# A change to a kernel

A Trainium2 kernel in Tile for eight cores. Each change is traced through the code before it is run; then its result is given, and at the end why.

## The inputs

From the reference program:

~~~python
D_MODEL = 1024
BATCH = 1
SEQ = 512
DEPTH = 2
GLA_HEADS = 4
GLA_DK = D_MODEL // (4 * GLA_HEADS)
GLA_DV = D_MODEL // (2 * GLA_HEADS)
GLA_GATE_RANK = 16
GLA_GATE_TEMP = 16.0
GLA_CHUNK = 64
MOBA_HEADS = 8
MOBA_DH = D_MODEL // (2 * MOBA_HEADS)
MOBA_BLOCK = 256
MOBA_TOPK = 3
MOBA_QCHUNK = 32
CONV_CH = D_MODEL // 2
CONV_K = 3
POOL_CH = D_MODEL // 2
POOL_WINDOWS = (2, 4, 8, 16)
POOL_GROUP = POOL_CH // len(POOL_WINDOWS)
D_FF = 4 * D_MODEL
EPS = 1e-6
GLA_QK = GLA_HEADS * GLA_DK
GLA_V = GLA_HEADS * GLA_DV
MOBA_W = MOBA_HEADS * MOBA_DH
EVEN_SPLITS = (GLA_QK, GLA_QK, GLA_V, GLA_V, GLA_GATE_RANK, MOBA_W, MOBA_W, MOBA_W)
EVEN_IN = sum(EVEN_SPLITS)
ODD_SPLITS = (CONV_CH, CONV_CH, CONV_CH, POOL_CH)
ODD_IN = sum(ODD_SPLITS)
N_EVEN = (DEPTH + 1) // 2
N_ODD = DEPTH // 2
kernel_name = "hybrid_gla_moba_conv_pool_trunk"
_drawn_inputs = setup_float32
def setup_float32(seed: int = 0) -> dict:
    key = jax.random.key(0)
    ks = jax.random.split(key, 16)
    f32 = jnp.float32
    def nrm(k, shape, fan_in):
        return jax.random.normal(k, shape, f32) * (fan_in ** -0.5)
    def gain(k, shape):
        return 1.0 + 0.02 * jax.random.normal(k, shape, f32)
    return {
        "x": jax.random.normal(ks[0], (BATCH, SEQ, D_MODEL), f32),
        "norm_mix": gain(ks[1], (DEPTH, D_MODEL)),
        "norm_mlp": gain(ks[2], (DEPTH, D_MODEL)),
        "w_o": nrm(ks[3], (DEPTH, D_MODEL, D_MODEL), D_MODEL),
        "w1": nrm(ks[4], (DEPTH, D_MODEL, D_FF), D_MODEL),
        "w2": nrm(ks[5], (DEPTH, D_FF, D_MODEL), D_FF),
        "even_w_in": nrm(ks[6], (N_EVEN, D_MODEL, EVEN_IN), D_MODEL),
        "gla_w_gate2": nrm(ks[7], (N_EVEN, GLA_GATE_RANK, GLA_QK), GLA_GATE_RANK),
        "gla_b_gate": 0.1 * jax.random.normal(ks[8], (N_EVEN, GLA_QK), f32),
        "gla_out_norm": gain(ks[9], (N_EVEN, GLA_DV)),
        "moba_q_norm": gain(ks[10], (N_EVEN, MOBA_DH)),
        "moba_k_norm": gain(ks[11], (N_EVEN, MOBA_DH)),
        "odd_w_in": nrm(ks[12], (N_ODD, D_MODEL, ODD_IN), D_MODEL),
        "conv_w": nrm(ks[13], (N_ODD, CONV_K, CONV_CH), CONV_K),
        "pool_w": nrm(ks[14], (N_ODD, len(POOL_WINDOWS), POOL_GROUP, POOL_GROUP), POOL_GROUP),
        "pool_scale": gain(ks[15], (N_ODD, POOL_CH)),
    }
def setup_float32(seed=0):
    import zlib
    import numpy as np
    out = dict(_drawn_inputs(seed))
    spreads = {}
    factors = {'gla_b_gate': 2.681,
     'gla_out_norm': 13.836,
     'moba_q_norm': 8.0,
     'moba_k_norm': 8.0,
     'pool_scale': 26.186,
     'norm_mlp': 4.692}
    for name, (base, spread) in spreads.items():
        noise = np.random.default_rng([zlib.crc32(name.encode()), seed]).standard_normal(out[name].shape)
        drawn = base * np.exp(spread * noise) if base else spread * noise
        out[name] = jnp.asarray(drawn.astype(out[name].dtype))
    for name, factor in factors.items():
        out[name] = (out[name] * factor).astype(out[name].dtype)
    return out
def setup_inputs():
    return {k: jnp.asarray(v).astype(jnp.bfloat16) for k, v in setup_float32(0).items()}
~~~

## The kernel

This version passes the check below. Parts that the changes do not touch are left out, as marked.

~~~python
import contextlib
import numpy as np
import concourse.bass as bass
from concourse import mybir
AF = mybir.ActivationFunctionType
OP = mybir.AluOpType
BF = mybir.dt.bfloat16
F32 = mybir.dt.float32
AX = mybir.AxisListType
CORES8 = ("core_a", "core_b", "hbm")
G = [list(range(8))]
NEG = -1.0e30
EPS = 1e-6
NT = 512
def input_shard_spec():
    return {
        "w1": (None, None, CORES8),
        "w2": (None, CORES8, None),
        "gla_out_norm": (None, "hbm"),
        "gla_b_gate": (None, ("core_a", "core_b")),
        "gla_w_gate2": (None, None, ("core_a", "core_b")),
    }
# ... lines 23 to 38 left out
def kernel(tc, ins, outs):
    nc = tc.nc
    act = nc.scalar.activation
    ve = nc.vector
    te = nc.tensor
# ... lines 44 to 48 left out
    with tc.sbuf_pool(name="sb", bufs=1) as sb, tc.psum_pool(name="ps", bufs=8) as pp:
        cur = [sb]
        def S(shape, dt, name):
            return cur[0].tile(shape, dt, name=name)
        def windows(t, n):
            a = t[:]
            return bass.AP(a.tensor, a.offset, [list(a.ap[0]), [64 * n, 8], [1, 80 * n]])
        def P(name, dt=F32, n=None):
            return pp.tile([128, n or (512 if dt == F32 else 1024)], dt, name=name, tag="p")
        wo0 = S([128, 8, 1024], BF, "wo0")
        w1s = [S([128, 8, 512], BF, f"w1_{l}") for l in range(2)]
        w2s = [S([128, 4, 1024], BF, f"w2_{l}") for l in range(2)]
# ... lines 61 to 63 left out
        par = S([128, 48], F32, "par")
# ... lines 65 to 67 left out
        ident = S([128, 128], BF, "ident")
        ones = S([128, 128], BF, "ones")
        sel = S([128, 4, 64], BF, "sel")
        epsb = S([128, 1], F32, "epsb")
        oneb = S([128, 1], F32, "oneb")
        xoT = S([128, 8, 80], BF, "xoT")
        msg = S([128, 528], BF, "msg")
        oall = S([128, 8, 80], BF, "oall")
        es = contextlib.ExitStack()
        early = es.enter_context(tc.sbuf_pool(name="early", bufs=1))
        cur[0] = early
        x_d = ins["x"][0]
# ... lines 80 to 88 left out
        wA = S([128, 8, 128], BF, "wA")
        wB = S([128, 8, 128], BF, "wB")
        wC = S([128, 8, 80], BF, "wC")
        wV = S([128, 8, 192], BF, "wV")
        def wslice(dst, off):
            nc.sync.dma_start(out=dst, in_=wd[:, :, bass.ds(off, 64)])
        nc.sync.dma_start(out=wC[:, :, 64:80], in_=wd[:, :, 1536:1552])
# ... lines 96 to 148 left out
        resetm = S([128, 4, 128], F32, "resetm")
        nc.gpsimd.memset(resetm[:], 1.0)
        nc.gpsimd.memset(resetm[:, :, 0:1], 0.0)
        V = S([128, 4, 256], BF, "V")
        nc.gpsimd.memset(V[:, :, 0:64], 1.0)
        nc.gpsimd.memset(sel[:], 0.0)
        nc.gpsimd.tensor_copy(band[:], band_f[:])
        idv = ident[:, :].rearrange("p (r q) -> p q r", q=16)
        selr = S([128, 16], F32, "selr")
        cdiag = sb.tile([128, 12, 128], BF, name="cdiag")
        nc.gpsimd.memset(qh[64:67, :], 1.0)
        nc.gpsimd.memset(qh[64:65, :], 0.0)
        wod = ins["w_o"][0]
        for h in range(2):
            for a in range(2):
                nc.sync.dma_start(out=wo0[h * 64:(h + 1) * 64, a * 4:(a + 1) * 4, :],
                                  in_=wod[h * 512 + a * 256:h * 512 + (a + 1) * 256, :].rearrange("(r p) c -> p r c", p=64))
        def load_up(l, ks, gate=None):
            w1d = ins["w1"][l].rearrange("(k p) c -> p k c", p=128)
            for a in ks:
                held(nc.sync.dma_start(out=w1s[l][:, 2 * a:2 * a + 2, :], in_=w1d[:, 2 * a:2 * a + 2, :]), gate)
        def load_down(l, ks, gate=None):
            w2d = ins["w2"][l].rearrange("(k p) c -> p k c", p=128)
            for a in ks:
                held(nc.sync.dma_start(out=w2s[l][:, a:a + 1, :], in_=w2d[:, a:a + 1, :]), gate)
        def held(dma, gate):
            if gate is not None:
                tc.add_manual_dep(dma.ins, gate.ins.name,
                                  mybir.DependencyInfo(mybir.DependencyClass.Sync, mybir.DependencyReason.SCHED_ONLY),
                                  reason="hold bulk load")
        load_up(0, range(4))
        load_down(0, range(4))
        load_up(1, (0, 1))
        def load_win1(ks, gate=None):
            for k in ks:
                held(nc.sync.dma_start(out=win1[:, k, :], in_=ins["odd_w_in"][0, k * 128:(k + 1) * 128, :]), gate)
        def load_wo1(ks, gate):
            for k in ks:
                held(nc.sync.dma_start(out=wo1[:, k, :], in_=ins["w_o"][1, k * 128:(k + 1) * 128, :]), gate)
        def load_half(k, h, gate):
            held(nc.sync.dma_start(out=win1[:, k, h * 1024:(h + 1) * 1024],
                                   in_=ins["odd_w_in"][0, k * 128:(k + 1) * 128, h * 1024:(h + 1) * 1024]), gate)
        ET = mybir.EngineType
        H, L = slice(64, 128), slice(0, 64)
# ... lines 193 to 198 left out
        rst = S([128, 4], F32, "rst")
# ... lines 200 to 204 left out
        cMr = S([128, 4, 128], F32, "cMr")
        ms = contextlib.ExitStack()
        ms.enter_context(tc.manual_schedule(engines={ET.PE, ET.Activation, ET.DVE}))
# ... lines 208 to 211 left out
        def ssum(i):
            act(out=junk[i % 2][:], in_=xt[i][:], func=AF.Square, accum_out=ssq[:, i:i + 1])
        def xtr(i, split):
# ... lines 215 to 220 left out
            if split < 8:
# ... lines 222 to 224 left out
                for k in range(split, 8):
                    act(out=xT[:, k, t], in_=p2[:, k * 128:(k + 1) * 128], func=AF.Copy, scale=g0[:, k:k + 1])
        def proj(pt, w, m, h, ks=range(8)):
            t = slice(h * 256, (h + 1) * 256)
            for k in ks:
                te.matmul(pt[0:m, t], w[:, k, :], xT[:, k, t], start=(k == 0), stop=(k == 7))
# ... lines 231 to 244 left out
        pC, prb, pA, pZ, pB, pn = P("pC"), P("prb"), P("pA"), P("pZ"), P("pB"), P("pn")
# ... lines 246 to 250 left out
        ls = S([128, NT], F32, "ls")
        zz = S([128, NT], F32, "zz")
        ra = zz
# ... lines 254 to 257 left out
        silu = S([64, NT], F32, "silu")
# ... lines 259 to 261 left out
        bcf = bc[:].rearrange("p n c -> p (n c)")
        qg = S([128, NT], BF, "qg")
        kg = S([128, NT], BF, "kg")
        proj(pC, wC, 80, 0)
        te.transpose(pcp[:, 80:84], rowsB[:], ident[0:4, 0:4])
        for i in range(4):
            te.matmul(prb[0:80, i * 128:(i + 1) * 128], rstb[:, i:i + 1].broadcast_to([128, 80]), ident[:],
                      start=True, stop=True)
        ve.tensor_copy(parB[:], pcp[:, 80:84])
        proj(pC, wC, 80, 1)
        act(out=rb[:], in_=prb[0:80, :], func=AF.Copy)
        proj(pA, wA, 128, 0)
        ve.tensor_tensor(out=glr[64:80, :], in0=pC[64:80, :], in1=rb[64:80, :], op=OP.mult)
        ve.tensor_tensor(out=zz[L, :], in0=pC[L, :], in1=rb[L, :], op=OP.mult)
        proj(pA, wA, 128, 1, range(4))
        te.matmul(pZ[H, :], wg[64:80, :], glr[64:80, :], start=True, stop=True)
        proj(pA, wA, 128, 1, range(4, 8))
        act(out=ab[H, :], in_=pZ[H, :], func=AF.Abs, bias=parB[H, 0:1])
        act(out=ab[L, :], in_=zz[L, :], func=AF.Abs)
        ve.tensor_scalar(out=zz[H, :], in0=pZ[H, :], scalar1=parB[H, 0:1], scalar2=None, op0=OP.add)
        ve.tensor_scalar(out=qn[:], in0=parB[L, 1:2], scalar1=0.125, scalar2=None, op0=OP.mult)
        act(out=ab[:], in_=ab[:], func=AF.Exp, scale=-1.0)
        act(out=sqq[:], in_=pA[L, :], func=AF.Square)
        act(out=ab[:], in_=ab[:], func=AF.Ln, bias=oneb[:])
        ve.tensor_copy(kh[64:67, :], ali_f[64:67, :])
        ve.scalar_tensor_tensor(out=ls[:], in0=zz[:], scalar=0.0, in1=ab[:], op0=OP.min, op1=OP.subtract)
        lsn = ls[H, :].rearrange("p (n c) -> p n c", n=4)
        ve.tensor_copy(fd[H, :], lsn[:, 1:4, 0])
        ve.tensor_reduce(out=lsn[:, :, 0], in_=lsn[:, :, 1:64], op=OP.add, axis=AX.X, negate=True)
        ve.tensor_tensor_scan(out=bcf[H, :], data0=resetm[H].rearrange("p n c -> p (n c)"), data1=ls[H, :], initial=0.0,
                              op0=OP.mult, op1=OP.add)
# ... lines 293 to 299 left out
        pv = [P("pv0"), P("pv1")]
        def vproj(i, ks=range(8)):
            for k in ks:
                te.matmul(pv[i // 2][:, (i % 2) * 192:(i % 2 + 1) * 192], xT[:, k, i * 128:(i + 1) * 128], wV[:, k, :],
                          start=(k == 0), stop=(k == 7))
        def vcopy(i):
            o = (i % 2) * 192
            act(out=V[:, i, 64:256], in_=pv[i // 2][:, o:o + 192], func=AF.Copy, scale=rst[:, i:i + 1])
        vproj(0, range(6))
        te.matmul(pn[H, :], ones[L, 0:64], sqk[:], start=False, stop=True, skip_group_check=True)
        vproj(0, range(6, 8))
        for i in range(1, 4):
            vproj(i)
        act(out=rs[:], in_=pn[:], func=AF.Ln, scale=1.0 / 64)
        act(out=silu[:], in_=ls[L, :], func=AF.Exp)
        act(out=rs[:], in_=rs[:], func=AF.Exp, scale=-0.5)
        nc.gpsimd.tensor_tensor(out=silu[:], in0=silu[:], in1=ra[L, :], op=OP.mult)
        ve.scalar_tensor_tensor(out=kh[L, :], in0=pB[L, :], scalar=parB[L, 2:3], in1=rs[H, :], op0=OP.mult, op1=OP.mult)
        ve.tensor_tensor(out=fd[H, :], in0=fd[H, :], in1=bc[H, 1:4, 0], op=OP.subtract)
        ve.scalar_tensor_tensor(out=qh[L, :], in0=pA[L, :], scalar=qn[:], in1=rs[L, :], op0=OP.mult, op1=OP.mult)
        ve.tensor_tensor(out=ff[H, :], in0=bc[H, 0:3, 127], in1=fd[H, :], op=OP.add)
        act(out=ek[H, :], in_=bcf[H, :], func=AF.Exp, scale=-1.0 / 16)
        act(out=eq[H, :], in_=bcf[H, :], func=AF.Exp, scale=1.0 / 16)
        for i in range(4):
            vcopy(i)
        s1c, s1b = P("s1c"), P("s1b")
        pkT = P("pkT", BF)
        s1a, pAt = P("s1a"), P("pAt")
        s1 = {0: (s1b, 384), 1: (s1c, 0), 2: (s1b, 0), 3: (s1a, 0)}
        at = S([128, 4, 128], BF, "at")
        kT = S([128, 3, 64], BF, "kT")
        nm_ = S([128, 4], BF, "negm")
        pm = P("pm")
# ... lines 333 to 338 left out
        ve.tensor_tensor(out=kg[H, :], in0=pB[H, :], in1=ek[H, :], op=OP.mult)
# ... lines 340 to 342 left out
        def negmax(i):
            pt, o = s1[i]
            with nc.allow_low_precision(reason="softmax max rounded to bf16 is used for both numerator and sum"):
                ve.tensor_reduce(out=nm_[:, i:i + 1], in_=pt[:, o:o + (i + 1) * 128], op=OP.max, axis=AX.X, negate=True)
        def rowmax(a, b):
            for i in range(a, b):
                te.matmul(pm[64:65, i * 128:(i + 1) * 128], nm_[:, i:i + 1], ident[:], start=True, stop=True)
            act(out=qh[64:65, a * 128:b * 128], in_=pm[64:65, a * 128:b * 128], func=AF.Copy)
        s2a, s2b, s2c = P("s2a"), P("s2b"), P("s2c")
        s2 = {0: (s2a, 0), 1: (s2a, 128), 2: (s2b, 0), 3: (s2c, 0)}
        pT = S([128, 4, 512], BF, "pT")
        def score2(i):
            pt, o = s2[i]
            q0 = slice(i * 128, (i + 1) * 128)
            for kt in range(i + 1):
                te.matmul(pt[:, o + kt * 128:o + (kt + 1) * 128], kh[K67, kt * 128:(kt + 1) * 128], qh[K67, q0],
                          start=(kt == 0 and i != 1), stop=False, skip_group_check=True)
            n = (i + 1) * 128
            te.matmul(pt[:, o + i * 128:o + n], ident[:], mL[:], start=False, stop=True, skip_group_check=True)
            act(out=pT[:, i, 0:n], in_=pt[:, o:o + n], func=AF.Exp)
        pO = P("pO")
        def pvm(i):
            for kt in range(i + 1):
                te.matmul(pO[:, i * 128:(i + 1) * 128], V[:, kt, 0:128], pT[:, i, kt * 128:(kt + 1) * 128],
                          start=(kt == 0), stop=(kt == i))
        U = S([128, 3, 128], BF, "U")
# ... lines 369 to 371 left out
        negmax(0)
        negmax(1)
        ve.scalar_tensor_tensor(out=qg[H, :], in0=pA[H, :], scalar=0.125, in1=eq[H, :], op0=OP.mult, op1=OP.mult)
        rowmax(0, 2)
        negmax(2)
        negmax(3)
        for i in range(4):
            t = slice(i * 128, (i + 1) * 128)
            te.matmul(pAt[:, t], kg[H, t], qg[H, t], start=True, stop=True)
        score2(0)
        score2(1)
        ve.tensor_tensor(out=kT[:], in0=pkT[:, 0:192].rearrange("p (a b) -> p a b", a=3),
                         in1=rst[:, 0:3].unsqueeze(2).broadcast_to([128, 3, 64]), op=OP.mult)
        ve.tensor_tensor(out=at[:], in0=pAt[:].rearrange("p (n c) -> p n c", n=4), in1=cMr[:], op=OP.mult)
        rowmax(2, 4)
        for n in range(3):
            te.matmul(pS[H, n * 128:(n + 1) * 128], kT[:, n, :], V[:, n, 128:256], start=True, stop=True)
        score2(2)
        score2(3)
        ve.tensor_scalar(out=W0[H, :], in0=pS[H, 0:128], scalar1=ff[H, 0:1], scalar2=None, op0=OP.mult)
        ve.tensor_tensor(out=W1[H, :], in0=W0[H, :], in1=pS[H, 128:256], op=OP.add)
        act(out=U[H, 0, :], in_=W0[H, :], func=AF.Copy)
        ve.scalar_tensor_tensor(out=W2[H, :], in0=W1[H, :], scalar=ff[H, 1:2], in1=pS[H, 256:384], op0=OP.mult, op1=OP.add)
        ve.tensor_scalar(out=U[H, 1, :], in0=W1[H, :], scalar1=ff[H, 1:2], scalar2=None, op0=OP.mult)
        ve.tensor_scalar(out=U[H, 2, :], in0=W2[H, :], scalar1=ff[H, 2:3], scalar2=None, op0=OP.mult)
        pvm(0)
        pvm(1)
        pG = P("pG")
        pvm(2)
        for i in range(4):
            t = slice(i * 128, (i + 1) * 128)
            te.matmul(pG[:, t], V[:, i, 128:256], at[:, i, :], start=(i == 0), stop=(i == 0), skip_group_check=True)
        pvm(3)
        for i in range(1, 4):
            t = slice(i * 128, (i + 1) * 128)
            te.matmul(pG[:, t], U[H, i - 1, :], qg[H, t], start=False, stop=True, skip_group_check=True)
        og2 = S([128, NT], BF, "og2")
        rD = S([128, NT], F32, "rD")
        rg = S([64, NT], F32, "rg")
        act(out=rD[L, :], in_=pO[L, :], func=AF.Ln)
        act(out=og2[:], in_=pG[:], func=AF.Square)
        pN = P("pN")
        for i in range(4):
            te.matmul(pN[L, i * 128:(i + 1) * 128], e128[:, i:i + 1].broadcast_to([128, 64]), ident[:], start=(i == 0), stop=False,
                      skip_group_check=True)
        te.matmul(pN[L, :], ones[:, 0:64], og2[:], start=False, stop=True, skip_group_check=True)
        act(out=rD[H, :], in_=rD[L, :], func=AF.Exp, scale=-1.0)
        ve.tensor_tensor(out=msgm[H], in0=v8(pO[H, :]), in1=v8(rD[H, :]), op=OP.mult)
        ve.tensor_tensor(out=silu[:], in0=pG[L, :], in1=silu[:], op=OP.mult)
        act(out=rg[:], in_=pN[L, :], func=AF.Ln, scale=1.0 / 128)
        act(out=rg[:], in_=rg[:], func=AF.Exp, scale=-0.5)
        sent = ve.scalar_tensor_tensor(out=msgm[L], in0=v8(rg[:]), scalar=parB[L, 3:4], in1=v8(silu[:]),
                                       op0=OP.mult, op1=OP.mult)
        pxo = P("pxo", BF)
# ... lines 426 to 431 left out
        te.transpose(ppar[:, 0:48], rows[:], ident[0:48, 0:48])
        ve.tensor_copy(par[:], ppar[:, 0:48])
        ve.tensor_reduce(out=selr[:], in_=idv, op=OP.add, axis=AX.X)
        for i in range(4):
            ve.tensor_copy(sel[:, i, :].rearrange("p (q i) -> p q i", i=4)[:, :, i], selr[:])
        for n in range(12):
            nc.gpsimd.tensor_scalar(out=cdiag[:, n, :], in0=ident[:], scalar1=col(32 + n), scalar2=None, op0=OP.mult)
        ms.close()
        load_half(0, 0, sent)
        load_half(0, 1, sent)
        load_half(1, 0, sent)
        with tc.collective(replica_groups=G, shared_outs=[oall[:]], sems=1) as cc:
            (rs_,) = cc.sems
            inc = cc.remote_dma_broadcast_einops(oall[:], windows(msg, 1), remote_sem=rs_, rearrange="R p S f -> S p R f")
            cc.wait_inc(rs_, inc, acquire=[oall[:]])
        es.close()
        late = es.enter_context(tc.sbuf_pool(name="late", bufs=1, reuse_waits="tile"))
        cur[0] = late
        def proj_part(l, a, po, oin, wo, T, ks, k0):
            for b in range(2):
                m = a * 2 + b
                for k in ks:
                    te.matmul(po[:, b * T:(b + 1) * T], wo[:, k, m * 128:(m + 1) * 128], oin[:, k, :],
                              start=(k == k0 and b == 0), stop=(k == (3 if k0 else 7)), skip_group_check=True)
        def out_proj(l, oin, wo, xres, T, xnew, gath):
            sq = S([128, 8, T], BF, f"sqm{l}")
            hg = [S([128, 2, 64], BF, f"hg{l}_{a}") for a in range(4)]
            po_ = [P(f"po{l}_{a}") for a in range(4)]
            pms = P(f"pms{l}")
            if l:
                for a in range(2):
                    proj_part(l, a, po_[a], oin, wo, T, (4, 5, 6, 7), 4)
            with tc.collective(replica_groups=G, shared_outs=[g[:] for g in gath], sems=4) as cc:
                incs = []
                for a in range(4):
                    po = po_[a]
                    proj_part(l, a, po, oin, wo, T, (0, 1, 2, 3) if l and a < 2 else ((4, 5, 6, 7, 0, 1, 2, 3) if l else range(8)), 4 if l else 0)
                    pv = po[:, 0:2 * T].rearrange("p (b t) -> p b t", b=2)
                    ve.tensor_tensor(out=xnew[:, 2 * a:2 * a + 2, :], in0=pv, in1=xres[:, 2 * a:2 * a + 2, :], op=OP.add)
                    gg = par[:, 16 + 8 * l + 2 * a:16 + 8 * l + 2 * a + 2].unsqueeze(2).broadcast_to([128, 2, 64])
                    last = ve.tensor_tensor(out=hg[a][:], in0=xnew[:, 2 * a:2 * a + 2, T - 64:T], in1=gg, op=OP.mult)
                    incs.append(cc.remote_dma_broadcast_einops(gath[a][:], hg[a][:], remote_sem=cc.sems[a],
                                                               repeat="R p b t -> S p R b t"))
                    act(out=sq[:, 2 * a:2 * a + 2, :], in_=xnew[:, 2 * a:2 * a + 2, :], func=AF.Square)
                for a in range(4):
                    cc.wait_inc(cc.sems[a], incs[a], acquire=[gath[a][:]])
            return sq, pms, last
        def mlp_up(l, gath, hook=None):
            aT = late.tile([128, 4, NT], BF, name=f"aT{l}", tag="aT", bufs=1)
            pa = [P(f"pa{l}_{f}") for f in range(4)]
            for a in range(4):
                for f in range(4):
                    for b in range(2):
                        k = a * 2 + b
                        mm = te.matmul(pa[f][:].rearrange("p (r t) -> p r t", r=8), w1s[l][:, k, f * 128:(f + 1) * 128],
                                       gath[a][:, :, b, :], start=(k == 0), stop=(k == 7))
                if hook:
                    hook(a, mm)
            for f in range(4):
                t = late.tile([128, NT], F32, name=f"relu{l}_{f}", tag="relu", bufs=2)
                act(out=t[:], in_=pa[f][:], func=AF.Relu)
                ve.tensor_tensor(out=aT[:, f, :], in0=t[:], in1=t[:], op=OP.mult)
            return aT
        ms2 = contextlib.ExitStack()
        ms2.enter_context(tc.manual_schedule(engines={ET.PE, ET.Activation, ET.DVE}))
        T0 = 80
        xm0 = S([128, 8, T0], F32, "xm0")
        ga0 = [late.tile([128, 8, 2, 64], BF, name=f"ga0_{a}", tag=f"ga{a}", bufs=1) for a in range(4)]
        sq0, pms0, hg_last = out_proj(0, oall, wo0, xoT, T0, xm0, ga0)
        load_half(1, 1, hg_last)
        load_win1([2, 3, 4, 5, 6], hg_last)
        load_half(7, 0, hg_last)
        r2b = S([128, T0], F32, "r2b")
        def hook0(a, mm):
            if a == 0:
                for k in range(8):
                    te.matmul(pms0[:, 0:T0], ones[:], sq0[:, k, :], start=(k == 0), stop=(k == 7))
                act(out=r2b[:], in_=pms0[:, 0:T0], func=AF.Ln, scale=1.0 / 1024, bias=epsb[:])
                act(out=r2b[:], in_=r2b[:], func=AF.Exp, scale=-1.0)
# ... lines 511 to 516 left out
        pmo = [late.tile([128, 1056], BF, name=f"pmo{a}", tag=f"pm{a}", bufs=1) for a in range(4)]
# ... lines 518 to 520 left out
        r2bb = r2b[:].unsqueeze(1).broadcast_to([128, 2, T0])
        def x1_tail(a, src):
            sl = slice(2 * a, 2 * a + 2)
            ve.tensor_tensor(out=xq[:, sl, :], in0=src, in1=r2bb, op=OP.mult)
            ve.tensor_tensor(out=x1[:, sl, :], in0=xq[:, sl, :], in1=xm0[:, sl, :], op=OP.add)
            ve.tensor_tensor(out=h1[:, sl, :], in0=x1[:, sl, :],
                             in1=par[:, 8 + 2 * a:10 + 2 * a].unsqueeze(2).broadcast_to([128, 2, T0]), op=OP.mult)
            act(out=sq1[:, sl, :], in_=x1[:, sl, :], func=AF.Square)
        def x1_dve(a):
            sl = slice(2 * a, 2 * a + 2)
            ve.tensor_reduce(out=xs[:, sl, :].rearrange("p b t -> p (b t)"), in_=rcv[a][:].rearrange("p r f -> p f r"),
                             op=OP.add, axis=AX.X)
            x1_tail(a, xs[:, sl, :].rearrange("p b t -> p (b t)").rearrange("p (t b) -> p b t", b=2))
        def x1_pe(a, px):
            for r in range(8):
                te.matmul(px[:, 0:160], ident[:], rcv[a][:, r, :], start=(r == 0), stop=(r == 7))
            x1_tail(a, px[:, 0:160].rearrange("p (t b) -> p b t", b=2))
        cc_rs = es.enter_context(contextlib.ExitStack())
        cc = cc_rs.enter_context(tc.collective(replica_groups=G, shared_outs=[g[:] for g in rcv], sems=4))
        incs = []
        for a in range(4):
# ... lines 542 to 555 left out
            if a == 2:
                cc.wait_inc(cc.sems[0], incs[0], acquire=[rcv[0][:]])
                x1_dve(0)
        cc.wait_inc(cc.sems[1], incs[1], acquire=[rcv[1][:]])
        x1_dve(1)
        cc.wait_inc(cc.sems[2], incs[2], acquire=[rcv[2][:]])
        cc.wait_inc(cc.sems[3], incs[3], acquire=[rcv[3][:]])
        cc_rs.close()
        pr1 = P("pr1")
# ... lines 565 to 567 left out
        t0s = (0, 14, 14, 16)
        def inproj(js, ks):
            mm = None
            for k in ks:
                for j in js:
                    n = T0 - t0s[j]
                    for c in range(4):
                        m = gsrc[j] + c
                        mm = te.matmul(pu[j][:, c * n:(c + 1) * n], win1[:, k, m * 128:(m + 1) * 128], h1[:, k, t0s[j]:],
                                       start=(k == 0 and c == 0), stop=(k == 7), skip_group_check=True)
            return mm
        def inproj_u(ks):
            for k in ks:
                mm = te.matmul(pu[0][0:T0, :], h1[:, k, :], win1[:, k, 1536:2048], start=(k == 0), stop=(k == 7))
            return mm
        def ssq1(ks):
            for k in ks:
                te.matmul(pr1[:, 0:T0], ones[:], sq1[:, k, :], start=(k == 0), stop=False, skip_group_check=True)
                te.matmul(pr1[0:T0, T0:T0 + 1], sq1[:, k, :], ones[:, 0:1], start=False, stop=(k == 7), skip_group_check=True)
        mm = inproj_u((0, 1))
# ... lines 588 to 621 left out
        py = px2
# ... lines 623 to 625 left out
        ve.tensor_tensor(out=cgr[:], in0=v4(pu[1], 66), in1=b4(r1q[:, 14:], 66), op=OP.mult)
        ve.tensor_copy(pl[:], v4(pb, 64))
        ve.tensor_tensor(out=zc[:], in0=v4(pu[2], 66), in1=cgr[:], op=OP.mult)
# ... lines 629 to 635 left out
        ve.tensor_tensor(out=od1[:, 4:8, :], in0=v4(py, 64),
                         in1=par[:, 44:48].unsqueeze(2).broadcast_to([128, 4, 64]), op=OP.mult)
        ve.tensor_tensor(out=bgs[:], in0=v4(pu[3], 64), in1=b4(r1[:, 16:], 64), op=OP.mult)
        ve.tensor_tensor(out=od1[:, 0:4, :], in0=v4(pc, 64), in1=bgs[:], op=OP.mult)
        xm1 = S([128, 8, 64], F32, "xm1")
        ga1 = [late.tile([128, 8, 2, 64], BF, name=f"ga1_{a}", tag=f"ga{a}", bufs=1) for a in range(4)]
        sq2, pms1, _ = out_proj(1, od1, wo1, x1[:, :, 16:80], 64, xm1, ga1)
        r3 = S([64, 1], F32, "r3")
        xr = S([64, 1024], F32, "xr")
        xmb = S([128, 8, 64], BF, "xmb")
        ve.tensor_copy(xmb[:], xm1[:])
        def hook1(a, mm):
            if a == 0:
                load_down(1, range(4), mm)
                for k in range(8):
                    te.matmul(pms1[0:64, 0:1], sq2[:, k, :], ones[:, 0:1], start=(k == 0), stop=(k == 7))
                act(out=r3[:], in_=pms1[0:64, 0:1], func=AF.Ln, scale=1.0 / 1024, bias=epsb[0:64, :])
                act(out=r3[:], in_=r3[:], func=AF.Exp, scale=-1.0)
            if a == 1:
                pxr = P("pxr", BF)
                for c in range(8):
                    te.transpose(pxr[0:64, c * 128:(c + 1) * 128], xmb[:, c, :], ident[:])
                ve.tensor_copy(xr[:], pxr[0:64, :])
        aT1 = mlp_up(1, ga1, hook1)
        WD = (256, 256, 256, 128, 128)
        OF = (0, 256, 512, 768, 896)
        NP = len(WD)
        pm2 = [late.tile([128, 4, w], BF, name=f"pm2_{c}", tag=f"pm{c}", bufs=1) for c, w in enumerate(WD)]
        rc2 = [S([128, 4, w], BF, f"rc2_{c}") for c, w in enumerate(WD)]
        xout = [S([64, w], BF, f"xout{c}") for c, w in enumerate(WD)]
        ev = [S([64, 8, w], BF, f"ev{c}") for c, w in enumerate(WD)]
        od = outs[0][0].rearrange("(r t) f -> t r f", t=64)
        cc_t = es.enter_context(contextlib.ExitStack())
        cc = cc_t.enter_context(tc.collective(replica_groups=G, shared_outs=[g[:] for g in rc2 + ev], sems=2 * NP))
        incs = {}
        def down(c, mid=None):
            w, per = WD[c], 512 // WD[c]
            nb = 4 // per
            pws = [P(f"pd{c}_{q}") for q in range(nb)]
            order = [(f, i) for f in range(4) for i in range(4)] if c == 0 else \
                [(f, i) for i in range(4) for f in range(4)]
            for n, (f, i) in enumerate(order):
                te.matmul(pws[i // per][:, (i % per) * w:(i % per + 1) * w], aT1[:, f, i::4],
                          w2s[1][:, f, OF[c]:OF[c] + w], start=(f == 0 and i % per == 0), stop=(f == 3),
                          skip_group_check=True)
                if n == 7 and mid is not None:
                    mid()
            for q in range(nb):
                dst = pm2[c][:, per * q:per * (q + 1), :].rearrange("p a b -> p (a b)")
                if q:
                    ve.tensor_copy(dst, pws[q][:])
                else:
                    act(out=dst, in_=pws[q][:], func=AF.Copy)
            incs[c] = cc.remote_dma_broadcast_einops(rc2[c][:], pm2[c][:], remote_sem=cc.sems[c],
                                                     rearrange="R (S q) i f -> S (R q) i f")
        def arrived(c):
            cc.wait_inc(cc.sems[c], incs[c], acquire=[rc2[c][:]])
        def total(c):
            w = WD[c]
            pf = P(f"pf{c}")
            for i in range(4):
                te.matmul(pf[0:64, 0:w], sel[:, i, :], rc2[c][:, i, :], start=(i == 0), stop=(i == 3))
            ve.scalar_tensor_tensor(out=xout[c][:], in0=pf[0:64, 0:w], scalar=r3[:], in1=xr[:, OF[c]:OF[c] + w],
                                    op0=OP.mult, op1=OP.add)
            incs[NP + c] = cc.remote_dma_broadcast_einops(ev[c][:], xout[c][:], remote_sem=cc.sems[NP + c],
                                                          repeat="R p f -> S p R f")
        def finish(c):
            cc.wait_inc(cc.sems[NP + c], incs[NP + c], acquire=[ev[c][:]])
            nc.sync.dma_start(out=od[:, :, OF[c]:OF[c] + WD[c]], in_=ev[c][:])
        def early(c):
            arrived(c)
            total(c)
        down(0)
        down(1)
        down(2, lambda: early(0))
        down(3)
        early(1)
        down(4)
        finish(0)
        early(2)
        finish(1)
        early(3)
        finish(2)
        early(4)
        finish(3)
        finish(4)
        cc_t.close()
        ms2.close()
        es.close()
~~~

## The check

Each version is built for the chip and then run in the instruction-level simulator with its race detector on. The run must end, and the outputs must be finite and agree with the reference within bounds. A version can fail by a data race, a semaphore race, a deadlock, NaN or inf, wrong values, a read of memory that it has not written, or a refusal by the build. The simulator fills memory that was never written with NaN and refuses most reads of bytes that still belong to an earlier tile. Tile gives a tile its slot at its first write; tiles of one tag take their slots in the order in which the code first writes them, while other ready work may be reordered; a deadlock over slots is found when the kernel is built.

## Change 1, to the kernel above

~~~diff
--- before.py
+++ after.py
@@ -262,20 +262,21 @@
         bcf = bc[:].rearrange("p n c -> p (n c)")
         qg = S([128, NT], BF, "qg")
         kg = S([128, NT], BF, "kg")
-        proj(pC, wC, 80, 0)
+        proj(pC, wC, 80, 0, range(5))
         te.transpose(pcp[:, 80:84], rowsB[:], ident[0:4, 0:4])
         for i in range(4):
             te.matmul(prb[0:80, i * 128:(i + 1) * 128], rstb[:, i:i + 1].broadcast_to([128, 80]), ident[:],
                       start=True, stop=True)
+        proj(pC, wC, 80, 0, range(5, 8))
         ve.tensor_copy(parB[:], pcp[:, 80:84])
         proj(pC, wC, 80, 1)
         act(out=rb[:], in_=prb[0:80, :], func=AF.Copy)
         proj(pA, wA, 128, 0)
         ve.tensor_tensor(out=glr[64:80, :], in0=pC[64:80, :], in1=rb[64:80, :], op=OP.mult)
         ve.tensor_tensor(out=zz[L, :], in0=pC[L, :], in1=rb[L, :], op=OP.mult)
-        proj(pA, wA, 128, 1, range(4))
+        proj(pA, wA, 128, 1, range(2))
         te.matmul(pZ[H, :], wg[64:80, :], glr[64:80, :], start=True, stop=True)
-        proj(pA, wA, 128, 1, range(4, 8))
+        proj(pA, wA, 128, 1, range(2, 8))
         act(out=ab[H, :], in_=pZ[H, :], func=AF.Abs, bias=parB[H, 0:1])
         act(out=ab[L, :], in_=zz[L, :], func=AF.Abs)
         ve.tensor_scalar(out=zz[H, :], in0=pZ[H, :], scalar1=parB[H, 0:1], scalar2=None, op0=OP.add)
@@ -305,21 +306,21 @@
         def vcopy(i):
             o = (i % 2) * 192
             act(out=V[:, i, 64:256], in_=pv[i // 2][:, o:o + 192], func=AF.Copy, scale=rst[:, i:i + 1])
-        vproj(0, range(6))
+        vproj(0, range(2))
         te.matmul(pn[H, :], ones[L, 0:64], sqk[:], start=False, stop=True, skip_group_check=True)
-        vproj(0, range(6, 8))
+        vproj(0, range(2, 8))
         for i in range(1, 4):
             vproj(i)
         act(out=rs[:], in_=pn[:], func=AF.Ln, scale=1.0 / 64)
-        act(out=silu[:], in_=ls[L, :], func=AF.Exp)
         act(out=rs[:], in_=rs[:], func=AF.Exp, scale=-0.5)
-        nc.gpsimd.tensor_tensor(out=silu[:], in0=silu[:], in1=ra[L, :], op=OP.mult)
         ve.scalar_tensor_tensor(out=kh[L, :], in0=pB[L, :], scalar=parB[L, 2:3], in1=rs[H, :], op0=OP.mult, op1=OP.mult)
         ve.tensor_tensor(out=fd[H, :], in0=fd[H, :], in1=bc[H, 1:4, 0], op=OP.subtract)
         ve.scalar_tensor_tensor(out=qh[L, :], in0=pA[L, :], scalar=qn[:], in1=rs[L, :], op0=OP.mult, op1=OP.mult)
         ve.tensor_tensor(out=ff[H, :], in0=bc[H, 0:3, 127], in1=fd[H, :], op=OP.add)
         act(out=ek[H, :], in_=bcf[H, :], func=AF.Exp, scale=-1.0 / 16)
         act(out=eq[H, :], in_=bcf[H, :], func=AF.Exp, scale=1.0 / 16)
+        act(out=silu[:], in_=ls[L, :], func=AF.Exp)
+        nc.gpsimd.tensor_tensor(out=silu[:], in0=silu[:], in1=ra[L, :], op=OP.mult)
         for i in range(4):
             vcopy(i)
         s1c, s1b = P("s1c"), P("s1b")
@@ -351,7 +352,7 @@
         s2a, s2b, s2c = P("s2a"), P("s2b"), P("s2c")
         s2 = {0: (s2a, 0), 1: (s2a, 128), 2: (s2b, 0), 3: (s2c, 0)}
         pT = S([128, 4, 512], BF, "pT")
-        def score2(i):
+        def score_mm(i):
             pt, o = s2[i]
             q0 = slice(i * 128, (i + 1) * 128)
             for kt in range(i + 1):
@@ -359,6 +360,9 @@
                           start=(kt == 0 and i != 1), stop=False, skip_group_check=True)
             n = (i + 1) * 128
             te.matmul(pt[:, o + i * 128:o + n], ident[:], mL[:], start=False, stop=True, skip_group_check=True)
+        def score_exp(i):
+            pt, o = s2[i]
+            n = (i + 1) * 128
             act(out=pT[:, i, 0:n], in_=pt[:, o:o + n], func=AF.Exp)
         pO = P("pO")
         def pvm(i):
@@ -372,23 +376,27 @@
         negmax(0)
         negmax(1)
         ve.scalar_tensor_tensor(out=qg[H, :], in0=pA[H, :], scalar=0.125, in1=eq[H, :], op0=OP.mult, op1=OP.mult)
+        ve.tensor_tensor(out=kT[:], in0=pkT[:, 0:192].rearrange("p (a b) -> p a b", a=3),
+                         in1=rst[:, 0:3].unsqueeze(2).broadcast_to([128, 3, 64]), op=OP.mult)
         rowmax(0, 2)
         negmax(2)
         negmax(3)
         for i in range(4):
             t = slice(i * 128, (i + 1) * 128)
             te.matmul(pAt[:, t], kg[H, t], qg[H, t], start=True, stop=True)
-        score2(0)
-        score2(1)
-        ve.tensor_tensor(out=kT[:], in0=pkT[:, 0:192].rearrange("p (a b) -> p a b", a=3),
-                         in1=rst[:, 0:3].unsqueeze(2).broadcast_to([128, 3, 64]), op=OP.mult)
-        ve.tensor_tensor(out=at[:], in0=pAt[:].rearrange("p (n c) -> p n c", n=4), in1=cMr[:], op=OP.mult)
-        rowmax(2, 4)
+        score_mm(0)
+        score_mm(1)
         for n in range(3):
             te.matmul(pS[H, n * 128:(n + 1) * 128], kT[:, n, :], V[:, n, 128:256], start=True, stop=True)
-        score2(2)
-        score2(3)
+        score_exp(0)
+        score_exp(1)
+        rowmax(2, 4)
+        score_mm(2)
+        score_mm(3)
+        score_exp(2)
+        score_exp(3)
         ve.tensor_scalar(out=W0[H, :], in0=pS[H, 0:128], scalar1=ff[H, 0:1], scalar2=None, op0=OP.mult)
+        ve.tensor_tensor(out=at[:], in0=pAt[:].rearrange("p (n c) -> p n c", n=4), in1=cMr[:], op=OP.mult)
         ve.tensor_tensor(out=W1[H, :], in0=W0[H, :], in1=pS[H, 128:256], op=OP.add)
         act(out=U[H, 0, :], in_=W0[H, :], func=AF.Copy)
         ve.scalar_tensor_tensor(out=W2[H, :], in0=W1[H, :], scalar=ff[H, 1:2], in1=pS[H, 256:384], op0=OP.mult, op1=OP.add)
@@ -397,29 +405,29 @@
         pvm(0)
         pvm(1)
         pG = P("pG")
-        pvm(2)
         for i in range(4):
             t = slice(i * 128, (i + 1) * 128)
             te.matmul(pG[:, t], V[:, i, 128:256], at[:, i, :], start=(i == 0), stop=(i == 0), skip_group_check=True)
-        pvm(3)
+        pvm(2)
         for i in range(1, 4):
             t = slice(i * 128, (i + 1) * 128)
             te.matmul(pG[:, t], U[H, i - 1, :], qg[H, t], start=False, stop=True, skip_group_check=True)
+        pvm(3)
         og2 = S([128, NT], BF, "og2")
         rD = S([128, NT], F32, "rD")
         rg = S([64, NT], F32, "rg")
+        act(out=og2[:], in_=pG[:], func=AF.Square)
         act(out=rD[L, :], in_=pO[L, :], func=AF.Ln)
-        act(out=og2[:], in_=pG[:], func=AF.Square)
         pN = P("pN")
         for i in range(4):
             te.matmul(pN[L, i * 128:(i + 1) * 128], e128[:, i:i + 1].broadcast_to([128, 64]), ident[:], start=(i == 0), stop=False,
                       skip_group_check=True)
         te.matmul(pN[L, :], ones[:, 0:64], og2[:], start=False, stop=True, skip_group_check=True)
+        act(out=rg[:], in_=pN[L, :], func=AF.Ln, scale=1.0 / 128)
         act(out=rD[H, :], in_=rD[L, :], func=AF.Exp, scale=-1.0)
+        act(out=rg[:], in_=rg[:], func=AF.Exp, scale=-0.5)
+        ve.tensor_tensor(out=silu[:], in0=pG[L, :], in1=silu[:], op=OP.mult)
         ve.tensor_tensor(out=msgm[H], in0=v8(pO[H, :]), in1=v8(rD[H, :]), op=OP.mult)
-        ve.tensor_tensor(out=silu[:], in0=pG[L, :], in1=silu[:], op=OP.mult)
-        act(out=rg[:], in_=pN[L, :], func=AF.Ln, scale=1.0 / 128)
-        act(out=rg[:], in_=rg[:], func=AF.Exp, scale=-0.5)
         sent = ve.scalar_tensor_tensor(out=msgm[L], in0=v8(rg[:]), scalar=parB[L, 3:4], in1=v8(silu[:]),
                                        op0=OP.mult, op1=OP.mult)
         pxo = P("pxo", BF)
@@ -433,7 +441,8 @@
         ve.tensor_copy(par[:], ppar[:, 0:48])
         ve.tensor_reduce(out=selr[:], in_=idv, op=OP.add, axis=AX.X)
         for i in range(4):
-            ve.tensor_copy(sel[:, i, :].rearrange("p (q i) -> p q i", i=4)[:, :, i], selr[:])
+            r0 = (i // 2) * 32
+            ve.tensor_copy(sel[:, i, r0:r0 + 32].rearrange("p (q i) -> p q i", i=2)[:, :, i % 2], selr[:])
         for n in range(12):
             nc.gpsimd.tensor_scalar(out=cdiag[:, n, :], in0=ident[:], scalar1=col(32 + n), scalar2=None, op0=OP.mult)
         ms.close()
@@ -447,56 +456,64 @@
         es.close()
         late = es.enter_context(tc.sbuf_pool(name="late", bufs=1, reuse_waits="tile"))
         cur[0] = late
-        def proj_part(l, a, po, oin, wo, T, ks, k0):
-            for b in range(2):
-                m = a * 2 + b
+        AGW = (1, 1, 2, 2, 2)
+        AGM = (0, 1, 2, 4, 6)
+        NA = len(AGW)
+        def proj_part(po, oin, wo, T, ms, ks, first, last):
+            for b, m in enumerate(ms):
                 for k in ks:
                     te.matmul(po[:, b * T:(b + 1) * T], wo[:, k, m * 128:(m + 1) * 128], oin[:, k, :],
-                              start=(k == k0 and b == 0), stop=(k == (3 if k0 else 7)), skip_group_check=True)
+                              start=(first and k == ks[0] and b == 0), stop=(last and k == ks[-1]), skip_group_check=True)
         def out_proj(l, oin, wo, xres, T, xnew, gath):
             sq = S([128, 8, T], BF, f"sqm{l}")
-            hg = [S([128, 2, 64], BF, f"hg{l}_{a}") for a in range(4)]
-            po_ = [P(f"po{l}_{a}") for a in range(4)]
+            hg = [S([128, w, 64], BF, f"hg{l}_{a}") for a, w in enumerate(AGW)]
+            po_ = [P(f"po{l}_{a}") for a in range(NA)]
             pms = P(f"pms{l}")
+            ms_ = [range(m, m + w) for m, w in zip(AGM, AGW)]
             if l:
-                for a in range(2):
-                    proj_part(l, a, po_[a], oin, wo, T, (4, 5, 6, 7), 4)
-            with tc.collective(replica_groups=G, shared_outs=[g[:] for g in gath], sems=4) as cc:
+                for a in range(3):
+                    proj_part(po_[a], oin, wo, T, ms_[a], (4, 5, 6, 7), True, False)
+            with tc.collective(replica_groups=G, shared_outs=[g[:] for g in gath], sems=NA) as cc:
                 incs = []
-                for a in range(4):
+                for a, w in enumerate(AGW):
                     po = po_[a]
-                    proj_part(l, a, po, oin, wo, T, (0, 1, 2, 3) if l and a < 2 else ((4, 5, 6, 7, 0, 1, 2, 3) if l else range(8)), 4 if l else 0)
-                    pv = po[:, 0:2 * T].rearrange("p (b t) -> p b t", b=2)
-                    ve.tensor_tensor(out=xnew[:, 2 * a:2 * a + 2, :], in0=pv, in1=xres[:, 2 * a:2 * a + 2, :], op=OP.add)
-                    gg = par[:, 16 + 8 * l + 2 * a:16 + 8 * l + 2 * a + 2].unsqueeze(2).broadcast_to([128, 2, 64])
-                    last = ve.tensor_tensor(out=hg[a][:], in0=xnew[:, 2 * a:2 * a + 2, T - 64:T], in1=gg, op=OP.mult)
+                    if l and a < 3:
+                        proj_part(po, oin, wo, T, ms_[a], (0, 1, 2, 3), False, True)
+                    else:
+                        proj_part(po, oin, wo, T, ms_[a], (4, 5, 6, 7, 0, 1, 2, 3), True, True)
+                    sl = slice(AGM[a], AGM[a] + w)
+                    pv = po[:, 0:w * T].rearrange("p (b t) -> p b t", b=w)
+                    ve.tensor_tensor(out=xnew[:, sl, :], in0=pv, in1=xres[:, sl, :], op=OP.add)
+                    gg = par[:, 16 + 8 * l + AGM[a]:16 + 8 * l + AGM[a] + w].unsqueeze(2).broadcast_to([128, w, 64])
+                    last = ve.tensor_tensor(out=hg[a][:], in0=xnew[:, sl, T - 64:T], in1=gg, op=OP.mult)
                     incs.append(cc.remote_dma_broadcast_einops(gath[a][:], hg[a][:], remote_sem=cc.sems[a],
                                                                repeat="R p b t -> S p R b t"))
-                    act(out=sq[:, 2 * a:2 * a + 2, :], in_=xnew[:, 2 * a:2 * a + 2, :], func=AF.Square)
-                for a in range(4):
+                    act(out=sq[:, sl, :], in_=xnew[:, sl, :], func=AF.Square)
+                for a in range(NA):
                     cc.wait_inc(cc.sems[a], incs[a], acquire=[gath[a][:]])
             return sq, pms, last
-        def mlp_up(l, gath, hook=None):
+        def mlp_up(l, gath, hook=None, order="p x -> p x", grouped="p x -> p x", **dims):
             aT = late.tile([128, 4, NT], BF, name=f"aT{l}", tag="aT", bufs=1)
             pa = [P(f"pa{l}_{f}") for f in range(4)]
-            for a in range(4):
+            for a, w in enumerate(AGW):
                 for f in range(4):
-                    for b in range(2):
-                        k = a * 2 + b
+                    for b in range(w):
+                        k = AGM[a] + b
                         mm = te.matmul(pa[f][:].rearrange("p (r t) -> p r t", r=8), w1s[l][:, k, f * 128:(f + 1) * 128],
                                        gath[a][:, :, b, :], start=(k == 0), stop=(k == 7))
-                if hook:
-                    hook(a, mm)
+                if hook and a:
+                    hook(a - 1, mm)
             for f in range(4):
                 t = late.tile([128, NT], F32, name=f"relu{l}_{f}", tag="relu", bufs=2)
                 act(out=t[:], in_=pa[f][:], func=AF.Relu)
-                ve.tensor_tensor(out=aT[:, f, :], in0=t[:], in1=t[:], op=OP.mult)
+                tv = t[:].rearrange(order, **dims)
+                ve.tensor_tensor(out=aT[:, f, :].rearrange(grouped, **dims), in0=tv, in1=tv, op=OP.mult)
             return aT
         ms2 = contextlib.ExitStack()
         ms2.enter_context(tc.manual_schedule(engines={ET.PE, ET.Activation, ET.DVE}))
         T0 = 80
         xm0 = S([128, 8, T0], F32, "xm0")
-        ga0 = [late.tile([128, 8, 2, 64], BF, name=f"ga0_{a}", tag=f"ga{a}", bufs=1) for a in range(4)]
+        ga0 = [late.tile([128, 8, w, 64], BF, name=f"ga0_{a}", tag=f"ga{a}", bufs=1) for a, w in enumerate(AGW)]
         sq0, pms0, hg_last = out_proj(0, oall, wo0, xoT, T0, xm0, ga0)
         load_half(1, 1, hg_last)
         load_win1([2, 3, 4, 5, 6], hg_last)
@@ -638,7 +655,7 @@
         ve.tensor_tensor(out=bgs[:], in0=v4(pu[3], 64), in1=b4(r1[:, 16:], 64), op=OP.mult)
         ve.tensor_tensor(out=od1[:, 0:4, :], in0=v4(pc, 64), in1=bgs[:], op=OP.mult)
         xm1 = S([128, 8, 64], F32, "xm1")
-        ga1 = [late.tile([128, 8, 2, 64], BF, name=f"ga1_{a}", tag=f"ga{a}", bufs=1) for a in range(4)]
+        ga1 = [late.tile([128, 8, w, 64], BF, name=f"ga1_{a}", tag=f"ga{a}", bufs=1) for a, w in enumerate(AGW)]
         sq2, pms1, _ = out_proj(1, od1, wo1, x1[:, :, 16:80], 64, xm1, ga1)
         r3 = S([64, 1], F32, "r3")
         xr = S([64, 1024], F32, "xr")
@@ -656,67 +673,69 @@
                 for c in range(8):
                     te.transpose(pxr[0:64, c * 128:(c + 1) * 128], xmb[:, c, :], ident[:])
                 ve.tensor_copy(xr[:], pxr[0:64, :])
-        aT1 = mlp_up(1, ga1, hook1)
-        WD = (256, 256, 256, 128, 128)
-        OF = (0, 256, 512, 768, 896)
-        NP = len(WD)
-        pm2 = [late.tile([128, 4, w], BF, name=f"pm2_{c}", tag=f"pm{c}", bufs=1) for c, w in enumerate(WD)]
-        rc2 = [S([128, 4, w], BF, f"rc2_{c}") for c, w in enumerate(WD)]
-        xout = [S([64, w], BF, f"xout{c}") for c, w in enumerate(WD)]
-        ev = [S([64, 8, w], BF, f"ev{c}") for c, w in enumerate(WD)]
+        aT1 = mlp_up(1, ga1, hook1, "p (s h q i) -> p s h q i", "p (h i s q) -> p s h q i", s=8, h=2, q=16)
+        PC = ((0, 64, 0), (256, 64, 0), (512, 64, 0), (768, 32, 0), (768, 32, 32))
+        NP = len(PC)
+        W = 256
+        pm2 = [late.tile([128, n // 16, W], BF, name=f"pm2_{c}", tag=f"pm{c}", bufs=1) for c, (o, n, h) in enumerate(PC)]
+        rc2 = [S([128, n // 16, W], BF, f"rc2_{c}") for c, (o, n, h) in enumerate(PC)]
+        xout = [S([64, W], BF, f"xout{c}") for c in range(NP)]
+        ev = [S([64, 8, W], BF, f"ev{c}") for c in range(NP)]
         od = outs[0][0].rearrange("(r t) f -> t r f", t=64)
         cc_t = es.enter_context(contextlib.ExitStack())
-        cc = cc_t.enter_context(tc.collective(replica_groups=G, shared_outs=[g[:] for g in rc2 + ev], sems=2 * NP))
+        rows_of = [slice(h, h + n) for o, n, h in PC]
+        cc = cc_t.enter_context(tc.collective(
+            replica_groups=G, shared_outs=[g[:] for g in rc2] + [ev[c][rows_of[c]] for c in range(NP)], sems=2 * NP))
         incs = {}
         def down(c, mid=None):
-            w, per = WD[c], 512 // WD[c]
-            nb = 4 // per
+            o, n, h = PC[c]
+            per = n // 16
+            nb = per // 2
             pws = [P(f"pd{c}_{q}") for q in range(nb)]
-            order = [(f, i) for f in range(4) for i in range(4)] if c == 0 else \
-                [(f, i) for i in range(4) for f in range(4)]
-            for n, (f, i) in enumerate(order):
-                te.matmul(pws[i // per][:, (i % per) * w:(i % per + 1) * w], aT1[:, f, i::4],
-                          w2s[1][:, f, OF[c]:OF[c] + w], start=(f == 0 and i % per == 0), stop=(f == 3),
-                          skip_group_check=True)
-                if n == 7 and mid is not None:
+            order = [(f, i) for f in range(4) for i in range(per)] if c == 0 else \
+                [(f, i) for i in range(per) for f in range(4)]
+            for j, (f, i) in enumerate(order):
+                te.matmul(pws[i // 2][:, (i % 2) * W:(i % 2 + 1) * W],
+                          aT1[:, f, (h // 16 + i) * 128:(h // 16 + i + 1) * 128], w2s[1][:, f, o:o + W],
+                          start=(f == 0 and i % 2 == 0), stop=(f == 3), skip_group_check=True)
+                if j == 7 and mid is not None:
                     mid()
             for q in range(nb):
-                dst = pm2[c][:, per * q:per * (q + 1), :].rearrange("p a b -> p (a b)")
+                dst = pm2[c][:, 2 * q:2 * q + 2, :].rearrange("p a b -> p (a b)")
                 if q:
                     ve.tensor_copy(dst, pws[q][:])
                 else:
                     act(out=dst, in_=pws[q][:], func=AF.Copy)
             incs[c] = cc.remote_dma_broadcast_einops(rc2[c][:], pm2[c][:], remote_sem=cc.sems[c],
                                                      rearrange="R (S q) i f -> S (R q) i f")
-        def arrived(c):
+        def total(c):
+            o, n, h = PC[c]
+            per, R = n // 16, rows_of[c]
             cc.wait_inc(cc.sems[c], incs[c], acquire=[rc2[c][:]])
-        def total(c):
-            w = WD[c]
             pf = P(f"pf{c}")
-            for i in range(4):
-                te.matmul(pf[0:64, 0:w], sel[:, i, :], rc2[c][:, i, :], start=(i == 0), stop=(i == 3))
-            ve.scalar_tensor_tensor(out=xout[c][:], in0=pf[0:64, 0:w], scalar=r3[:], in1=xr[:, OF[c]:OF[c] + w],
+            for i in range(per):
+                te.matmul(pf[R, 0:W], sel[:, h // 16 + i, R], rc2[c][:, i, :], start=(i == 0),
+                          stop=(i == per - 1))
+            ve.scalar_tensor_tensor(out=xout[c][R, :], in0=pf[R, 0:W], scalar=r3[R, :], in1=xr[R, o:o + W],
                                     op0=OP.mult, op1=OP.add)
-            incs[NP + c] = cc.remote_dma_broadcast_einops(ev[c][:], xout[c][:], remote_sem=cc.sems[NP + c],
+            incs[NP + c] = cc.remote_dma_broadcast_einops(ev[c][R], xout[c][R, :], remote_sem=cc.sems[NP + c],
                                                           repeat="R p f -> S p R f")
         def finish(c):
-            cc.wait_inc(cc.sems[NP + c], incs[NP + c], acquire=[ev[c][:]])
-            nc.sync.dma_start(out=od[:, :, OF[c]:OF[c] + WD[c]], in_=ev[c][:])
-        def early(c):
-            arrived(c)
-            total(c)
+            o, n, h = PC[c]
+            cc.wait_inc(cc.sems[NP + c], incs[NP + c], acquire=[ev[c][rows_of[c]]])
+            nc.sync.dma_start(out=od[rows_of[c], :, o:o + W], in_=ev[c][rows_of[c]])
         down(0)
         down(1)
-        down(2, lambda: early(0))
+        down(2, lambda: total(0))
+        total(1)
         down(3)
-        early(1)
         down(4)
         finish(0)
-        early(2)
+        total(2)
         finish(1)
-        early(3)
+        total(3)
         finish(2)
-        early(4)
+        total(4)
         finish(3)
         finish(4)
         cc_t.close()
~~~

### Trace

1. The hunks, in order.
 - Front: `proj(pC, wC, 80, 0)` is split 5+3 around a transpose into `pcp` and the `prb` matmuls; `pA` half 1 is split 2+6 around the `pZ` matmul.
 - `vproj(0)` is split 2+6 around the `pn` matmul; the `silu` Exp and its gpsimd multiply move after `ek`, `eq`.
 - `score2` becomes `score_mm` and `score_exp`; `kT` moves before `rowmax(0, 2)`; `at` moves after `W0`.
 - `pvm(2)`, `pvm(3)` and the `pG` groups are reordered; the Ln/Exp tail is reordered.
 - `sel` is rebuilt with a 32-column split.
 - `out_proj`, `mlp_up`: five pieces, `AGW=(1,1,2,2,2)`, tags `ga0..ga4`, PSUM `po_` of 5, 5 semaphores.
 - `aT1` is reordered; the tail pieces `PC` split the last 256 columns by row halves; `down`, `total`, `finish` are rewritten.

2. Front splits. `proj` uses `start=(k == 0)`, `stop=(k == 7)`, so 0..4 then 5..7 form one group on `pC` columns 0..255. The intervening matmuls write `pcp` and `prb`, which are other tiles. `proj(pC, ..., 1)` starts on columns 256..511 only after k=7 of half 0, so clearing the bank's bits harms nothing. `pA` half 1 similarly brackets `pZ`. In `vproj(0, range(2))` the bracketed matmul targets `pn`, another bank. These close.

3. `silu`. Does a later write hit `ls` or `ra` before the moved Exp? `ra = zz`; between the old and new places the printed lines write `rs`, `kh`, `fd`, `qh`, `ff`, `ek`, `eq`. None is `ls` or `zz` by its printed name. The next `silu` use is the vector multiply with `pG`, still later. Closed, provided the omitted lines alias none of them; their declarations are left out.

4. `kT` reads `pkT` earlier. The `pkT` writers lie in the left-out lines 333 to 338 or 340 to 342, or in 369 to 371; all three ranges precede `negmax(0)`, and the new place follows it. So the writer is traced first. `at` still precedes its `pG` use, and `cMr` is unaltered. `W0` reads `pS`, whose three matmuls come before it.

5. Manual order and slots. Could the new score order deadlock? PE: `rowmax(0,2)`, `pAt`, `score_mm(0)`, `score_mm(1)`, `pS`, `rowmax(2,4)`. `score_mm(0)` first writes `s2a`, then `score_mm(2)` writes `s2b`, `score_mm(3)` `s2c`, `pvm(0)` `pO`, then `pG`, `pN`. One tag "p", 8 bufs. `pS` has its allocation in an omitted line. Before: `s2a` first, then `pS`, `s2b`, `s2c`, `pO`. Now: `s2a`, `pS`, `s2b`, `s2c`, `pO`. The first-write order is identical. Which older tiles must release? The order of first writes around there is `pC, prb, pA, pZ, pB, pn`, `pv0, pv1`, `s1b, s1c, s1a, pkT, pm, pAt, s2a, pS, s2b, s2c, pO, pG, pN`. Eight live: when `s2a` is wanted, earlier ones are `pA` (last read by `qg`), `pB` (by `kg`), `s1c,s1b,pkT,s1a,pAt,pm`. `qg` precedes on DVE and its PE inputs are done. At `pS`, releases include `pA`, `pB`, `pv`, all read before. `s2b` may need `pkT`, whose last read is now the early `kT`, or `s1a`/`s1b`/`s1c`, read by negmax. At `s2b` live tiles are `s1c`, `s1b`, `s1a` done after `negmax(3)`, `pAt`, `pm`, `s2a`, `pS`: at most four remain. `s2c`, `pO`: live `pAt`, `pm`, `s2a`, `pS`, `s2b`, so within eight. `pG` needs `at`, and `at` needs only `pAt` after `W0` on `pS`. No cycle.

6. `pG` group. `start=(i == 0)` on i=0 clears the bank; i=1..3 overwrite clear columns; the U matmuls add with `start=False`. Interposed `pvm(2)` writes `pO`, another bank. Within `pO` each `pvm(i)` is completed before the next start. The Square of `pG` and Ln of `pO` swap; `rg` Ln on ACT now waits on `pN`, whose matmul waits on `og2`, issued earlier on ACT. No loop. `rD[H]` reads `rD[L]` written before it.

7. `sel`. `selr` [128,16] is the reduction of ident over r: `selr[p,q]=1` for p%16==q. New: `sel[p, i, (i//2)*32 + q*2 + i%2]`. Columns 32..63 for i=0 remain zero from the memset. Row t = 32h+2q+(i%2), i=2h+i'. The input partition is R*16+q on the receiver, summed over senders R. So token 32h+2q+i' comes from piece i=2h+i'.

8. `aT1` order. `t` columns are s,t64, and "p (s h q i) -> p s h q i" with s=8,h=2,q=16 gives i=2: t64 = h*32+q*2+i. Written as "(h i s q)": column = (h*2+i)*128 + s*16+q. `down` takes `aT1[:, f, (h//16+i)*128 : +128]`; for h=32, h//16=2, i=0,1: blocks 2,3. For h=0, n=64: blocks 0..3. PSUM partition = s*16+q, matching "(S q)" on the send. The match with step 7 is exact. The grouped view is a 5-dim access pattern: p,s,h,q,i.
 Question: are five dims legal? Input `t` merges contiguously: (s h q i) strides 64,32,2,1, which collapses wholly to one run. Output strides: s 16, h 256, q 1, i 128. h and i merge only in order h,i (256=2*128), but the iteration order is s,h,q,i, so neither adjacent pair merges: s/h 16 vs 256, h/q, q/i no. So the output has partition plus four free dims, five in all.

9. Is that too many? The Trainium skill's SBUF page describes an operand as one start address with step/num pairs of a 4-D tensor layout, and says partitions come from dim 0 with a separate `num_active_channels`. Dim 0 carries the partition through the channel count, leaving four element dims: s 8, h 2, q 16, i 2 would just fit that. But this is a two-input instruction: the skill's scalar-operand page names `s3s3d3_tt` as the layout with "three 3-D patterns" and no immediate. A plain `tensor_tensor` takes no immediate and has two tensor inputs and one output, which fits that layout. Three element dims, partition aside, then have to carry s, h, q, i.

10. Could merging rescue it? Input step list 64, 32, 2, 1 collapses, but the output list 16, 256, 1, 128 with counts 8, 2, 16, 2 does not: 256 ≠ 2·1·16 order, 16·1 ≠ 256, and 2·128 is not q's step. Reordering all operands to h, i, s, q merges the output to [128,4],[1,128], yet the input then has 32, 1, 64, 2, with no adjacent merge. In each of these orders one operand therefore needs four dims. For `l=0` the default "p x -> p x" needs one dim. The failing call would be `aT1`, f=0.

11. `out_proj`. Pieces cover m 0; 1; 2,3; 4,5; 6,7, so `AGM` covers all 8. For l=1, a=0..2 start with ks (4..7) and later add (0..3) with start False; a=3,4 start at k=4. Bits: `b == 0` starts the bank, b=1 columns overwrite clear bits. PSUM tiles: 5 `po` plus pending `pms`, then 4 `pa`; each `po` is released by its `xnew` add on DVE, which depends on no later PE work. `hook(a - 1, mm)` runs for a=1..4, giving 0..3 as before. Gathers with w=1 are [128,8,1,64], matching "R p b t -> S p R b t".

12. Tail. `pf[R]` for R=32:64 uses `sel[:, 2+i, 32:64]`, 32 output partitions at quadrant 1; `r3[R]`, `xr[R]` share that start. Pieces 3 and 4 write separate `ev` tiles and disjoint `od` rows. Ten semaphores index 0..9. `pm2` tags pm0..pm2 hold 1024 elements, pm3 512, within the 1056 of `pmo`; pm4 is new. In `down(2)` j==7 ends i=1, so `pf0` comes between `pd2_0` and `pd2_1`; earlier tiles are evacuated by ACT and DVE first. `total(1)` waits on `down(1)`, sent earlier by every core. Closed.

13. Weighing: values, banks, slots and semaphores close. The remaining fault is the four-dim output of the `aT1` multiply against a three-dim two-input layout. It is met when the kernel is built, on every schedule. What stays uncertain is whether the builder splits such an operand, which the Trainium skill does not say. The forecast is a refusal by the build.

Verdict before the run: the build refuses it (chance of passing: 36 in 100).

### Result

The version passed the check.

## Why change 1 passed

A near version was refused by the build:

~~~text
AssertionError: matmul: the stationary operand (lhsT) lowers to [[2048, 128], [64, 8], [2, 16]], which must be a [K, M] pattern with exactly one free dimension (got 3 dims including the partition dim); slice or rearrange lhsT so its free dims merge (the compiler back end: "RHS AP can only have one free dimension")
~~~

From that version to this one (the hunks that bear on the fault; 2 others are left out):

~~~diff
--- before.py
+++ after.py
@@ -444,7 +442,6 @@
         ve.tensor_reduce(out=selr[:], in_=idv, op=OP.add, axis=AX.X)
         for i in range(4):
-            ve.tensor_copy(sel[:, i, :].rearrange("p (q i) -> p q i", i=4)[:, :, i], selr[:])
-        for i in range(2):
-            ve.tensor_copy(sel2[:, i, :].rearrange("p (q i) -> p q i", i=2)[:, :, i], selr[:])
+            r0 = (i // 2) * 32
+            ve.tensor_copy(sel[:, i, r0:r0 + 32].rearrange("p (q i) -> p q i", i=2)[:, :, i % 2], selr[:])
         for n in range(12):
             nc.gpsimd.tensor_scalar(out=cdiag[:, n, :], in0=ident[:], scalar1=col(32 + n), scalar2=None, op0=OP.mult)
@@ -496,5 +493,5 @@
                     cc.wait_inc(cc.sems[a], incs[a], acquire=[gath[a][:]])
             return sq, pms, last
-        def mlp_up(l, gath, hook=None):
+        def mlp_up(l, gath, hook=None, order="p x -> p x", grouped="p x -> p x", **dims):
             aT = late.tile([128, 4, NT], BF, name=f"aT{l}", tag="aT", bufs=1)
             pa = [P(f"pa{l}_{f}") for f in range(4)]
@@ -510,5 +507,6 @@
                 t = late.tile([128, NT], F32, name=f"relu{l}_{f}", tag="relu", bufs=2)
                 act(out=t[:], in_=pa[f][:], func=AF.Relu)
-                ve.tensor_tensor(out=aT[:, f, :], in0=t[:], in1=t[:], op=OP.mult)
+                tv = t[:].rearrange(order, **dims)
+                ve.tensor_tensor(out=aT[:, f, :].rearrange(grouped, **dims), in0=tv, in1=tv, op=OP.mult)
             return aT
         ms2 = contextlib.ExitStack()
@@ -676,5 +674,5 @@
                     te.transpose(pxr[0:64, c * 128:(c + 1) * 128], xmb[:, c, :], ident[:])
                 ve.tensor_copy(xr[:], pxr[0:64, :])
-        aT1 = mlp_up(1, ga1, hook1)
+        aT1 = mlp_up(1, ga1, hook1, "p (s h q i) -> p s h q i", "p (h i s q) -> p s h q i", s=8, h=2, q=16)
         PC = ((0, 64, 0), (256, 64, 0), (512, 64, 0), (768, 32, 0), (768, 32, 32))
         NP = len(PC)
@@ -698,7 +696,6 @@
                 [(f, i) for i in range(per) for f in range(4)]
             for j, (f, i) in enumerate(order):
-                src = aT1[:, f, i::4] if n == 64 else \
-                    aT1[:, f, :].rearrange("p (s t) -> p s t", s=8)[:, :, h + i:h + n:2]
-                te.matmul(pws[i // 2][:, (i % 2) * W:(i % 2 + 1) * W], src, w2s[1][:, f, o:o + W],
+                te.matmul(pws[i // 2][:, (i % 2) * W:(i % 2 + 1) * W],
+                          aT1[:, f, (h // 16 + i) * 128:(h // 16 + i + 1) * 128], w2s[1][:, f, o:o + W],
                           start=(f == 0 and i % 2 == 0), stop=(f == 3), skip_group_check=True)
                 if j == 7 and mid is not None:
@@ -718,5 +715,5 @@
             pf = P(f"pf{c}")
             for i in range(per):
-                te.matmul(pf[R, 0:W], (sel if n == 64 else sel2)[:, i, :], rc2[c][:, i, :], start=(i == 0),
+                te.matmul(pf[R, 0:W], sel[:, h // 16 + i, R], rc2[c][:, i, :], start=(i == 0),
                           stop=(i == per - 1))
             ve.scalar_tensor_tensor(out=xout[c][R, :], in0=pf[R, 0:W], scalar=r3[R, :], in1=xr[R, o:o + W],
~~~

The place most likely to break is the `down` matmul for the last two pieces, `(768, 32, 0)` and `(768, 32, 32)`, whose 128 stationary columns must be tokens 64s+32h+2q+i' over the eight receiving cores s (the S of "R (S q) i f -> S (R q) i f"), with the row half h counted here as 0 or 1. In the near version `aT1` kept token order and the slice was `[:, :, h + i:h + n:2]`. That is s at step 64, count 8, and q at step 2, count 16. Since 16 × 2 = 32, not 64, the two dims cannot merge, and the message prints `[[2048, 128], [64, 8], [2, 16]]`. The rule comes from the message: lhsT is a [K, M] pattern with exactly one free dimension. The full pieces used `i::4`, where 16 × 4 = 64 merges to step 4, count 128.

The new code moves the permutation to the write. "p (h i s q) -> p s h q i" puts token 64s+32h+2q+i' at column 128(2h+i')+16s+q, so `aT1[:, f, (h // 16 + i) * 128:(h // 16 + i + 1) * 128]` is one run of 128. The values hold because `sel` is rebuilt with `r0 = (i // 2) * 32`, and `total` reads `sel[:, h // 16 + i, R]`, also one free dim. The multiply's four-free-dim output was accepted in this build; execution on a chip is not run.

The trace in hindsight. Step 9 went wrong. It quoted `s3s3d3_tt` as "three 3-D patterns" and took that to be the layout the `aT1` multiply must lower to. The skill page names that layout to say it has no immediate. The SBUF page cited in the same step describes a 4-D tensor layout with the partition count held apart, and step 9 itself found that s 8, h 2, q 16, i 2 "would just fit". The narrower reading was chosen without a deciding line, and step 13 made it the forecast while admitting the builder's handling was unknown.

Step 10 also stops short: in order h, i, s, q the output `[128,4],[1,128]` merges into one run of 512. Its conclusion stands only for the orders it tried: in each, one operand needs four dims.

Steps 7 and 8 matched `sel` to `aT1` correctly, but no step asked why the permutation is paid at the write, or checked the stationary operand's free dims. The contiguous 128-column slice showed the answer. No second fault was named.

To carry over. When a change regroups the columns a matmul takes as its stationary operand, multiply out step and count to see that the free dims merge to one, and check that the selection matrix follows the new row order. Do not turn a layout named in passing for one instruction form into a dimension limit for an elementwise op.
